# A change to a kernel

A Trainium2 kernel in raw Bass. Each change is traced through the code before it is run; then its result is given, and at the end why.

## The inputs

From the reference program:

~~~python
D_MODEL = 1024
BATCH = 1
SEQ = 1024
DEPTH = 1
DEC_BATCH = 8
DEC_SEQ = 1
PAST_LEN = 2048
PAGE_SIZE = 128
N_HEADS = 8
HEAD_DIM = 64
ATTN_WIDTH = N_HEADS * HEAD_DIM
IDX_HEADS = 4
IDX_DIM = 64
TOPK_MAX = 256
QUERY_BLOCK = 128
ROPE_THETA = 500000.0
ROPE_FRACTION = 4
CHUNK = 128
GMLP_GROUPS = 4
GMLP_WIDTH = D_MODEL // 2
N_GROUPS = 4
EXPERTS_PER_GROUP = 8
EXPERT_DIM = D_MODEL // 4
TOP_K_IN_GROUP = 2
LN_EPS = 1e-5
DEEPNORM_ALPHA = (2 * DEPTH) ** 0.25
DEEPNORM_BETA = (8 * DEPTH) ** -0.25
NEG_INF = -1e30
kernel_name = 'hybrid_dsa_gmlp_hmoe_decode_step'
~~~

The reference program's inputs, by name, type and shape:

~~~text
x_prompt: float32 [1, 1024, 1024]
x_sample: float32 [8, 1, 1024]
cache_k: float32 [160, 128, 8, 64]
cache_v: float32 [160, 128, 8, 64]
cache_kidx: float32 [160, 128, 64]
page_table: int32 [8, 16]
w_in: float32 [1024, 4932]
gate_bias: float32 [2, 1024]
ln_v_g: float32 [512]
ln_v_b: float32 [512]
w_spatial: float32 [4, 128, 128]
b_spatial: float32 [4, 128]
w_branch_a: float32 [512, 1024]
w_branch_b: float32 [512, 1024]
w_o: float32 [1024, 1024]
ln1_g: float32 [1024]
ln1_b: float32 [1024]
w_router_group: float32 [1024, 4]
b_router_group: float32 [4]
w_router_expert: float32 [4, 1024, 8]
b_router_expert: float32 [4, 8]
w_expert_gate: float32 [4, 8, 1024, 256]
w_expert_up: float32 [4, 8, 1024, 256]
w_expert_down: float32 [4, 8, 256, 1024]
ln2_g: float32 [1024]
ln2_b: float32 [1024]
~~~

## The kernel

This version passes the check below. Parts that the changes do not touch are left out, as marked.

~~~python
from contextlib import ExitStack
import numpy as np
import concourse.bass as bass
from concourse import mybir
F32 = mybir.dt.float32
BF16 = mybir.dt.bfloat16
I32 = mybir.dt.int32
U32 = mybir.dt.uint32
ALU = mybir.AluOpType
ACT = mybir.ActivationFunctionType
AX = mybir.AxisListType
P = 128
D = 1024
KC = D // P
SEQ = 1024
N_SAMPLE = 8
NT = SEQ // P
# ... lines 18 to 20 left out
HD = 64
AW = HEADS * HD
IDX_HEADS = 4
# ... lines 24 to 30 left out
GW = 512
# ... lines 32 to 40 left out
class Chain:
    def __init__(self, eng, sem, start=0):
        self.eng, self.sem, self.n = eng, sem, start
    def __call__(self, ins, wait=True):
        ins.then_inc(self.sem, 1)
# ... lines 46 to 51 stand in the diff
    FEW = 32
    with nc.cleanup_on_exit(), ExitStack() as ctx:
        def sb(name, shape, dt=F32):
            return ctx.enter_context(nc.sbuf_tensor(name, shape, dt))
# ... lines 56 to 62 stand in the diff
        qki = sb("qkiT", [P, 3, SEQ + N_SAMPLE])
        x_few = sb("x_few", [P, KC, FEW])
        z = [sb(f"z{j}", [P, ZW]) for j in range(2)]
# ... lines 66 to 71 left out
        table = sb("page_table", [1, N_SAMPLE * PAGES], I32)
        qi_diag = sb("qi_diag", [P, PAIRS * (BH + 2 * IDX_HEADS)])
# ... lines 74 to 80 stand in the diff
        FIRST_BANKS = (0, 1, 4, 5)
        w_in = [sem(f"w_in{k}") for k in range(KC)]
        x_in = [sem(f"x_in{t}") for t in range(NT)]
        few_in, rest_in, const_in, table_in = sem("x_few_in"), sem("x_rest_in"), sem("const_in"), sem("table_in")
        lower_in, upper_in = ([sem(f"kidx_{half}_in{j}") for j in range(2)] for half in ("lower", "upper"))
        early_in = sem("w_uv_early_in")
        few_cleared = sem("few_cleared")
        acc_full = sem("acc_full")
        acc_read = sem("acc_read")
# ... lines 90 to 100 left out
        few_scored = sem("few_scored")
        few_read = sem("few_score_read")
# ... lines 103 to 108 stand in the diff
        TURN_FEW, PICK, TURN_WI, OWN_DOT, SCORE, LAST_SCORE = (1, 0), (1, 1), (1, 2), (4, 3), (5, 0), (5, 1)
        AFTER_FEW = 4
        def chunk_no(t, c):
            return 1 + 3 * t + c
        block = ctx.enter_context(nc.Block())
        def load_pages(eng, i, odd):
            with eng.Fori(0, PAGES) as n:
                page = eng.value_load(table[0:1, bass.ds(n + (odd * PAIRS + i) * PAGES, 1)],
                                      min_val=0, max_val=ins["kidx_pool"].shape[0] - 1)
                eng.dma_start(kidx[i % 2][odd * HD:(odd + 1) * HD, bass.ds(n * P, P)],
# ... lines 119 to 130 left out
        def _(sp):
            def load_x(t):
                sp.dma_start(x_all[:, :, t * P:(t + 1) * P], ins["x_tiles"][t]).then_inc(x_in[t], 16)
            sp.dma_start(x_few[:], ins["x_tiles"][NT, :, :, 0:FEW]).then_inc(few_in, 16)
# ... lines 135 to 145 left out
            sp.dma_start(x_all[:, :, SEQ:], ins["x_tiles"][NT, :, :, 0:N_SAMPLE]).then_inc(rest_in, 16)
            sp.wait_ge(table_in, 16)
            sp.wait_ge(roped, 1)
            sp.dma_start(outs["k_all"][SEQ:, :], zs[FEW:FEW + N_SAMPLE, :]).then_inc(few_out, 16)
            sp.dma_start(outs["kidx_all"][SEQ:, :],
                         zs[2 * FEW:2 * FEW + N_SAMPLE, IDX_HEADS * HD:(IDX_HEADS + 1) * HD]).then_inc(few_out, 16)
            sp.dma_start(outs["v_all"][SEQ:, :], zs[3 * FEW:3 * FEW + N_SAMPLE, :]).then_inc(few_out, 16)
            for t in range(NT):
# ... lines 154 to 157 left out
                sp.wait_ge(acc_read, AFTER_FEW + 5 * t + 5)
# ... lines 159 to 163 left out
                if t == NT - 2:
                    sp.wait_ge(few_scored, 5)
                    for k in range(KC // 2):
                        sp.dma_start(keep["w_uv"](k), ins["w_uv"][:, k, :]).then_inc(early_in, 16)
            sp.wait_ge(acc_full, 1 + 4 * NT)
            for k in range(KC // 2, KC):
                sp.dma_start(keep["w_uv"](k), ins["w_uv"][:, k, :]).then_inc(keep["w_uv_in"][k], 16)
            for j in range(2):
                sp.wait_ge(stored[j], 48 * NT // 2)
            sp.wait_ge(few_out, 48)
            sp.wait_ge(rest_in, 16)
            sp.wait_ge(early_in, 16 * KC // 2)
        @block.tensor
        def _(pe):
# ... lines 178 to 196 left out
            def make(t, g):
                if g == 0:
                    pe.wait_ge(x_in[t], 16)
                pe.wait_ge(acc_read, AFTER_FEW + 5 * (t - 1) + (4, 5, 6, 7)[g])
# ... lines 201 to 211 left out
            def turn(t):
                pe.wait_ge(roped, t + 2)
                for c, heads in enumerate((range(2 * HEADS, ROPE_HEADS + 1, 2), range(0, HEADS, 2), range(HEADS, 2 * HEADS, 2))):
                    no = chunk_no(t, c)
                    if no >= 2:
                        pe.wait_ge(turned_read, no - 1)
# ... lines 218 to 221 left out
            def pick():
                pe.wait_ge(turned_read, 1)
                pe.wait_ge(acc_read, AFTER_FEW + 4)
                for h, to in ((h, to) for h in range(IDX_HEADS) for to in (0, HD)):
                    half = (h % 2) * HD
# ... lines 227 to 233 left out
            def few_dot(i):
                if i == 0:
                    pe.wait_ge(diag_ready, 4)
                    pe.wait_ge(acc_read, AFTER_FEW + 5)
# ... lines 238 to 249 left out
            def few_score(c):
                pe.wait_ge(few_rectified, 5)
                bank, width = (DOT + c, 512) if c < 4 else (DOT, 1)
                nc.tensor.matmul(ps[0:N_SAMPLE, bank, 0:width], wi_diag[:], relu_s[:, c * 512:c * 512 + width],
                                 start=True, stop=True).then_inc(few_scored, 1)
            def score_dots(n):
                t, p = units[n]
# ... lines 257 to 261 left out
                for c in range(0, width, 512):
                    c1 = min(width, c + 512)
                    for e in range(2):
                        mm = nc.tensor.matmul(ps[:, DOT + 2 * e + c // 512, 0:c1 - c],
                                              qki[e * HD:(e + 1) * HD, p, t * P:(t + 1) * P],
# ... lines 267 to 272 stand in the diff
                    make(t, g)
                    if (t, g) == TURN_FEW:
# ... lines 275 to 291 left out
                    if (t, g) in unit_at:
                        score_dots(unit_at[t, g])
# ... lines 294 to 299 stand in the diff
                act.wait_ge(acc_full, 1)
                act.wait_ge(few_cleared, 1)
                wide = W_QKVI - IDX0
                nc.scalar.copy(zs[:, 0:wide], ps[:, FEW_BANK, 0:wide]).then_inc(acc_read, 1)
                for rows in (slice(0, 2 * FEW), slice(3 * FEW, 4 * FEW)):
                    nc.scalar.copy(zs[rows, wide:], ps[rows, FEW_BANK, wide:AW]).then_inc(acc_read, 1)
                act.wait_ge(picked, 1)
                nc.scalar.mul(wi[0:N_SAMPLE, TILES - 1, :], ps[0:N_SAMPLE, WI_BANK, 0:IDX_HEADS],
                              HD ** -0.5 * IDX_HEADS ** -0.5).then_inc(acc_read, 1)
            def read(t, g):
                bank = FIRST_BANKS[g] if t == 0 else g % 2
# ... lines 311 to 316 left out
                if g < 2:
                    nc.scalar.copy(z[t % 2][:, g * AW:(g + 1) * AW], ps[:, bank, :]).then_inc(acc_read, 1)
                elif g == 2:
                    nc.scalar.copy(z[t % 2][:, 2 * AW:ROPE_HEADS * HD],
                                   ps[:, bank, 0:W_QKVI - IDX0 - IDX_HEADS]).then_inc(acc_read, 1)
                    nc.scalar.mul(wi[:, t, :], ps[:, bank, W_QKVI - IDX0 - IDX_HEADS:W_QKVI - IDX0],
                                  HD ** -0.5 * IDX_HEADS ** -0.5).then_inc(acc_read, 1)
                else:
                    nc.scalar.copy(vb[t % 2][:], ps[:, bank, :]).then_inc(acc_read, 1)
# ... lines 326 to 334 left out
            def read_score(c, n):
                act.wait_ge(few_scored, n)
                bank, width = (DOT + c, 512) if c < 4 else (DOT, 1)
                nc.scalar.copy(score_s[:, c * 512:c * 512 + width], ps[0:N_SAMPLE, bank, 0:width]).then_inc(few_read, 1)
# ... lines 339 to 341 left out
            for t in range(NT):
                for g in range(4):
# ... lines 344 to 352 left out
                    if (t, g) == SCORE:
                        for n, c in enumerate((4, 1, 2, 3)):
                            read_score(c, n + 1)
                    if (t, g) == LAST_SCORE:
                        read_score(0, 5)
                    if (t, g) in unit_at:
# ... lines 359 to 364 stand in the diff
            def rotate(rows, heads, t):
                x1, x2 = heads[:, :, 0:ROT_HALF], heads[:, :, ROT_HALF:2 * ROT_HALF]
# ... lines 367 to 375 left out
            def rotate_few():
                dve.wait_ge(acc_read, 3)
                rotate(slice(0, 3 * FEW), zs[0:3 * FEW, :].rearrange("p (h d) -> p h d", d=HD), TILES - 1)
                own = zs[2 * FEW:3 * FEW, :]
                nc.vector.tensor_copy(own[:, (IDX_HEADS + 1) * HD:(IDX_HEADS + 2) * HD],
                                      own[:, IDX_HEADS * HD:(IDX_HEADS + 1) * HD]).then_inc(roped, 1)
            def rotate_tile(t):
                dve.wait_ge(acc_read, AFTER_FEW + 5 * t + 3)
# ... lines 384 to 386 left out
            def read_few_turned():
                dve.wait_ge(turned_full, 1)
                piece = ps[:, TURN, :].rearrange("p (n q) -> p n q", q=P)
                step(nc.vector.tensor_copy(qT[:, :, SEQ:], piece[:, :, 0:N_SAMPLE]), wait=False)
                nc.vector.tensor_copy(qki[:, :, SEQ:], piece[:, 0:3, 2 * FEW:2 * FEW + N_SAMPLE]).then_inc(turned_read, 1)
            def read_turned(t):
                for c, (to, n) in enumerate(((qki, 3), (qT, 4), (kT, 4))):
                    no = chunk_no(t, c)
                    dve.wait_ge(turned_full, no + 1)
                    nc.vector.tensor_copy(to[:, :, t * P:(t + 1) * P],
                                          ps[:, TURN + no % 2, 0:n * P].rearrange("p (n q) -> p n q", q=P)).then_inc(turned_read, 1)
            def make_diagonals():
                dve.wait_ge(picked, 2)
                for odd, q0 in enumerate((0, HD)):
                    to = qi_diag[q0:q0 + HD, :].rearrange("p (i s) -> p i s", s=BH + 2 * IDX_HEADS)
                    own = ps[q0:q0 + HD, WI_BANK, 0:BH].rearrange("p (h i two) -> p two i h", h=IDX_HEADS, two=2)
                    step(nc.vector.tensor_copy(to[:, :, odd * IDX_HEADS:(odd + 1) * IDX_HEADS], own[:, odd]), wait=False)
# ... lines 404 to 406 left out
                dve.wait_ge(acc_read, AFTER_FEW)
                nc.vector.tensor_tensor(wi_rows[:], ident[0:N_SAMPLE, 0:N_SAMPLE].unsqueeze(2).to_broadcast(spread),
                                        wi[0:N_SAMPLE, TILES - 1:TILES, :].to_broadcast(spread), ALU.mult).then_inc(diag_ready, 1)
            def read_wi():
                dve.wait_ge(wi_turned, 1)
                nc.vector.tensor_copy(wi_diag[:], ps[0:BH, FEW_BANK, 0:N_SAMPLE]).then_inc(diag_ready, 1)
            def sum_heads(n):
                t, p = units[n]
                dve.wait_ge(acc_read, AFTER_FEW + 5 * t + 4)
# ... lines 416 to 451 left out
def wait_alone(eng, sem, value, idle):
    eng.wait_ge(sem, value)
    eng.sem_inc(idle, 1)
def staggered(eng, n, stages, par=2, loop=True):
    deep = max(d for d, _ in stages)
    def at(s, j, runs):
# ... lines 458 to 460 left out
    whole = (n - deep) // par if loop else 0
# ... lines 462 to 470 left out
PIECES = [(n * PIECE, PIECE) for n in range(3)]
def choose_keys_and_gate(nc, ins, outs, keep, scratch):
    with nc.cleanup_on_exit(), ExitStack() as ctx:
        def sb(name, shape, dt=F32):
            return ctx.enter_context(nc.sbuf_tensor(name, shape, dt))
        def sem(name):
            return nc.alloc_semaphore(name)
        ident, score, score_s = keep["ident"], keep["score"], keep["score_s"]
        x_all, front, w_uv = keep["x_all"], keep["front"], keep["w_uv"]
# ... lines 480 to 489 left out
        vb = [sb(f"vb{j}", [P, GW]) for j in range(2)]
        stat = [sb(f"stat{j}", [P, 4]) for j in range(2)]
        minus_half = sb("minus_half", [P, 1])
        ln_v = sb("ln_v", [P, 2, GW])
# ... lines 494 to 497 left out
        N_SEARCH = NT - TOPK // P + 1
# ... lines 499 to 510 left out
        waste = spare.bitcast(BF16)
        counted = spare[0:N_SAMPLE, 0:PAST]
        hot = [spare[:, PAST * j:PAST * (1 + j)].bitcast(BF16).rearrange("p (g n) -> p g n", g=PAGES)
# ... lines 514 to 524 stand in the diff
        uv_read = sem("uv_read")
        act_step = sem("act_step")
        few_step = sem("few_step")
# ... lines 528 to 533 left out
        gm_turned = sem("gm_turned")
        gm_read = sem("gm_read")
        w_gate_in = [sem(f"w_gate_in{j}") for j in range(2)]
# ... lines 537 to 543 stand in the diff
        place_turned = sem("place_turned")
        hot_ready = sem("hot_ready")
        hot_used = sem("hot_used")
        idle = [sem(f"idle{n}") for n in range(3)]
        block = ctx.enter_context(nc.Block())
        N_CONST = 11
        @block.sync
        def _(sp):
            for to, name in ((w_sp[:], "w_spatial_t"), (ln_v[:, 0, :], "ln_v_g"), (ln_v[:, 1, :], "ln_v_b"),
# ... lines 553 to 555 left out
                src = ins[name]
                sp.dma_start(to, src.to_broadcast([P, src.shape[1]]) if src.shape[0] == 1 else src).then_inc(const_in, 16)
# ... lines 558 to 571 stand in the diff
                    sp.wait_ge(gates_full, blk * 9 + 9)
                    sp.dma_start(w_gate[j], ins["w_gate"][bass.ds(blk + 2, 1)]).then_inc(w_gate_in[j], 16)
            with sp.Fori(0, KC // 2 - 1) as i:
                for j in range(2):
                    store(i * 2 + j, j, False)
            for j in range(2):
# ... lines 578 to 601 stand in the diff
                if i == 1:
                    pe.wait_ge(masked, 1)
                pe.wait_ge(normed, i + 1)
                pe.wait_ge(biased, i * GROUPS)
                for g in range(GROUPS):
                    mm = nc.tensor.matmul(ps[:, MIX, g * P:(g + 1) * P], w_sp[:, g, :], vb[i % 2][:, g * P:(g + 1) * P],
                                          start=True, stop=True)
                mm.then_inc(mixed, 1)
            def turn(i):
                n = P if i else N_SAMPLE
                pe.wait_ge(gated, i + 1)
                if i >= 1:
                    pe.wait_ge(gm_read, i)
# ... lines 615 to 621 stand in the diff
                    mix(i - 1)
                    turn(i - 2)
            def last_mix(at, which):
# ... lines 625 to 644 stand in the diff
                                mm = nc.tensor.matmul(ps[:, SETS[at % 2][which], 0:n],
# ... lines 646 to 653 stand in the diff
            def turn_places():
                pe.wait_ge(placed, 1)
                for g in range(PAGES):
                    nc.tensor.transpose(ps[:, MIX, g * N_SAMPLE:(g + 1) * N_SAMPLE], score_s[:, g * P:(g + 1) * P],
# ... lines 658 to 667 stand in the diff
                            mm = nc.tensor.matmul(ps[:, TURN, b * 4 + half * 2:b * 4 + half * 2 + 2],
# ... lines 669 to 683 stand in the diff
                act.wait_ge(few_step, 5)
                nc.scalar.mul(stats[:, 1:2], stats[:, 0:1], -1.0 / GW).then_inc(few_step, 1)
                act.wait_ge(few_step, 6)
                nc.scalar.activation(squares, v, ACT.Square, bias=stats[:, 1:2], accum_out=stats[:, 2:3]).then_inc(few_step, 1)
                act.wait_ge(few_step, 7)
# ... lines 689 to 699 stand in the diff
                act.wait_ge(act_step, t * 3 + 1)
                nc.scalar.mul(stat[j][:, 1:2], stat[j][:, 0:1], -1.0 / GW).then_inc(act_step, 1)
# ... lines 702 to 704 left out
                nc.scalar.activation(ps[:, V, :], ps[:, V, :], ACT.Square, bias=stat[j][:, 1:2],
                                     accum_out=stat[j][:, 2:3]).then_inc(uv_read, 1)
                act.wait_ge(uv_read, t * 2 + 2)
                nc.scalar.mul(stat[j][:, 2:3], stat[j][:, 2:3], 1.0 / GW).then_inc(act_step, 1)
            def read_mix(i):
# ... lines 710 to 715 left out
                for g in range(GROUPS):
# ... lines 717 to 720 left out
                    else:
                        op = nc.scalar.activation(mixb[:, c], ps[:, MIX, c], ACT.Identity, bias=b_sp[:, 0, g:g + 1])
                    op.then_inc(biased, 1)
            def read_turned(i):
                act.wait_ge(gm_turned, i + 1)
                n, at = (P, (i - 1) * P) if i else (N_SAMPLE, SEQ)
                nc.scalar.copy(gmT[:, :, at:at + n],
                               ps[:, TURN, :].rearrange("p (g q) -> p g q", q=P)[:, :, 0:n]).then_inc(gm_read, 1)
# ... lines 729 to 736 left out
            with act.Fori(0, KC // 2) as i:
                for j in range(2):
# ... lines 739 to 746 stand in the diff
                                                          bias=gate_bias[:, which, bass.ds(i * 2 + j, 1)])
                            else:
                                op = nc.scalar.copy(to, src)
                            op.then_inc(gates_read, 1)
        @block.gpsimd
        def _(pool):
# ... lines 753 to 755 left out
            def normalise(i):
# ... lines 757 to 759 left out
                if i == 0:
                    pool.wait_ge(few_step, 8)
# ... lines 762 to 776 left out
            gate_u(LAST)
            with pool.Fori(0, KC // 2) as i:
# ... lines 779 to 785 stand in the diff
        @block.vector
        def _(dve):
            step = Chain(dve, taken)
            V = nc.vector
            mine = [score[t][:] for t in range(TOPK // P, NT)] + [score_s[:]]
            def column(tile, g, dt=F32):
                return tile[0:mine[g].shape[0], g:g + 1].bitcast(dt)
            def count_all(compare):
                at = 0
                for g, s in enumerate(mine):
                    n, width = s.shape
                    at += width
                    V.tensor_scalar(waste[0:n, at - width:at], s, column(bound, g), None, compare, ALU.add,
# ... lines 799 to 809 left out
            with dve.Fori(0, 31) as r:
                done = r * per_round + step.n
                count_all(ALU.is_ge)
                wait_alone(dve, taken, done + N_SEARCH, idle[0])
                V.tensor_scalar(reached[:], number[:], float(TOPK), -1.0, ALU.is_ge, ALU.mult).then_inc(taken, 1)
                wait_alone(dve, taken, done + (N_SEARCH + 1), idle[0])
                V.scalar_tensor_tensor(found_bits[:], reached[:], bit[:], found_bits[:],
                                       ALU.bitwise_and, ALU.bitwise_or).then_inc(taken, 1)
                wait_alone(dve, taken, done + (N_SEARCH + 2), idle[0])
                V.tensor_scalar(bit[:], bit[:], 1, None, ALU.logical_shift_right).then_inc(taken, 1)
                wait_alone(dve, taken, done + (N_SEARCH + 3), idle[0])
                V.scalar_tensor_tensor(bound[:].bitcast(I32), found_bits[:], bit[:], flip[:],
                                       ALU.bitwise_or, ALU.bitwise_xor).then_inc(taken, 1)
                wait_alone(dve, taken, done + (N_SEARCH + 4), idle[0])
# ... lines 824 to 863 left out
def attend(nc, ins, outs, keep, scratch):
    SCALE = HD ** -0.5
    PAIRS = HEADS // 2
    n_qh = N_SAMPLE * HEADS
    with nc.cleanup_on_exit(), ExitStack() as ctx:
        def sb(name, shape, dt=F32):
            return ctx.enter_context(nc.sbuf_tensor(name, shape, dt))
        def sem(name):
            return nc.alloc_semaphore(name)
        ident, qT, kT, v, attnT = (keep[n] for n in ("ident", "qT", "kT", "v", "attnT"))
# ... lines 874 to 891 left out
        ps = ctx.enter_context(nc.psum_tensor("ps_attn", [P, 8, 512], F32))
        TURN, OUT, SHARE = 4, 6, 7
# ... lines 894 to 911 left out
        order = list(reversed(range(NT)))
        units = [(t, hp) for t in order for hp in range(PAIRS)]
        N = len(units)
        LAST = N + 2
        narrow = order.index(3) * PAIRS
        query_at = {narrow + 2 + b: b for b in range(N_SAMPLE)}
        MAX_AT, EXP_AT, PROBS_AT, TURN_AT, WEIGH_AT = (max(query_at) + n for n in (1, 2, 3, 4, 5))
        chunks = [(n, e, c) for n, (t, hp) in enumerate(units) for c in range(0, t + 1, 4) for e in range(2)]
        chunk_of = {key: i for i, key in enumerate(chunks)}
        by = ["act" if c == 0 and (units[n][0] >= 4 or e == 0) else "dve" for n, e, c in chunks]
        copies = [by[:i + 1].count(by[i]) for i in range(len(chunks))]
        def pieces(n, c):
            return min(4, units[n][0] + 1 - c)
        def wait_copied(eng, i):
            eng.wait_ge(copied[by[i]], copies[i])
        def k_of(b, half):
# ... lines 928 to 936 stand in the diff
            sp.dma_start(keep["w_a"][:], ins["w_a"]).then_inc(w_a_in, 16)
            sp.wait_ge(w_a_in, 16)
        @block.gpsimd
        def _(pool):
            def gather(to, name, b, arrived):
                for half in range(2):
                    pool.indirect_dma_start(out=to(b, half), out_offset=None, in_=ins[name],
                                            in_offset=bass.IndirectOffsetOnAxis(ap=rows[:, 2 * b + half:2 * b + half + 1], axis=0)
                                            ).then_inc(arrived, 16)
            def gather_own(to, name, b, arrived):
# ... lines 947 to 952 stand in the diff
            pool.wait_ge(own_ready, 1)
            pool.wait_ge(k_in, 32 * N_SAMPLE)
# ... lines 955 to 965 left out
        def _(pe):
            def make_logits(n):
                t, hp = units[n]
# ... lines 969 to 990 left out
            def weigh(n):
                t, hp = units[n]
                if hp == 0 and n > 0:
                    pe.wait_ge(out_read, order.index(t))
# ... lines 995 to 1003 left out
            def spread_shares(t):
                at = order.index(t)
                pe.wait_ge(inverted, at + 1)
                if at >= 1:
                    pe.wait_ge(shares_in, at)
# ... lines 1009 to 1073 left out
        def copy_chunk(eng, copy, who, n, c):
            for e in range(2):
                i = chunk_of[n, e, c]
                if by[i] == who:
                    if n >= 2:
                        eng.wait_ge(weighted, n - 1)
                    eng.wait_ge(turned, i + 1)
                    wide = pieces(n, c) * P
                    copy(probsT[n % 2][:, e, c * P:c * P + wide],
                         ps[:, TURN + i % 2, 0:wide]).then_inc(copied[who], 1)
        @block.scalar
        def _(act):
            for s in range(LAST):
                if 0 <= s - 1 < N:
                    copy_chunk(act, nc.scalar.copy, "act", s - 1, 0)
                if s < N:
                    t, hp = units[s]
                    for e in range(2):
                        act.wait_ge(masked, 2 * s + e + 1)
                        if hp == 0 and e == 0 and s >= 2 * PAIRS:
                            act.wait_ge(spread, order.index(t) - 1)
# ... lines 1095 to 1102 left out
                if s >= 2 and units[s - 2][1] == PAIRS - 1:
                    at = order.index(units[s - 2][0])
                    act.wait_ge(spread, at + 1)
                    if at >= 1:
                        act.wait_ge(out_read, at)
                    nc.scalar.copy(shares[:], ps[:, SHARE, :]).then_inc(shares_in, 1)
            for g in range(2):
                act.wait_ge(s_out, g + 1)
                nc.scalar.copy(product[g][:], ps[:, 1 + 2 * g, :]).then_inc(s_copied, 1)
# ... lines 1112 to 1117 stand in the diff
            dve.wait_ge(own_in, 16)
            nc.vector.tensor_tensor(own_row[0:1, :], own_f[:], own_b[:], ALU.add).then_inc(own_ready, 1)
            dve.wait_ge(const_in, 16)
            def sample_logits(b):
# ... lines 1122 to 1124 left out
                for half in range(2):
                    step(nc.vector.tensor_tensor(product[half][:], k_of(b, half),
                                                 ps[:, 1 + 2 * (b % 2), :], ALU.mult))
                    last = nc.vector.tensor_reduce(lg[:, half, b * HEADS:(b + 1) * HEADS],
                                                   product[half][:].rearrange("p (h d) -> p h d", d=HD), AX.X, ALU.add)
                    if half == 0:
# ... lines 1131 to 1145 left out
            def share_out(t):
                dve.wait_ge(weighted, (order.index(t) + 1) * PAIRS)
                dve.wait_ge(shares_in, order.index(t) + 1)
# ... lines 1149 to 1151 left out
            for s in range(LAST):
                if s < N:
                    t, hp = units[s]
                    mask = masks[t][:] if t >= TOPK // P else first[:, t * P:t * P + (t + 1) * P]
                    for e in range(2):
                        banks = ps[:, 2 * e:2 * e + 2, :].rearrange("p b c -> p (b c)")[:, 0:(t + 1) * P]
                        dve.wait_ge(logits, 2 * s + e + 1)
                        if s >= 2:
                            dve.wait_ge(turned, chunk_of[s - 2, e, units[s - 2][0] // 4 * 4] + 1)
# ... lines 1161 to 1187 left out
N_EXPERTS = 32
# ... lines 1189 to 1196 left out
def merge_and_route(nc, ins, outs, keep, scratch):
    with nc.cleanup_on_exit(), ExitStack() as ctx:
        def sb(name, shape, dt=F32):
            return ctx.enter_context(nc.sbuf_tensor(name, shape, dt))
        def sem(name):
            return nc.alloc_semaphore(name)
# ... lines 1203 to 1232 left out
        ps = ctx.enter_context(nc.psum_tensor("ps_merge", [P, 8, 512], F32))
# ... lines 1234 to 1256 left out
        units = [(blk, p) for p in range(len(PIECES)) for blk in range(KC)]
        tiles = [TILES - 1] + list(range(NT))
        FEW = 32
# ... lines 1260 to 1263 left out
        def _(sp):
            def load_gates(n):
                blk, p = units[n]
                c0, width = PIECES[p]
                for which, name in ((0, "gate_a"), (1, "merged_b")):
                    sp.dma_start(gates[n % 3][:, which, 0:width],
                                 scratch[name][blk, :, c0:c0 + width]).then_inc(gates_in[n % 3], 16)
# ... lines 1271 to 1322 left out
        def _(pe):
# ... lines 1324 to 1367 left out
            def rank(i):
                pe.wait_ge(picked, i + 1)
                to = ps[:, 3 + i % 2, 0:N_EXPERTS]
# ... lines 1371 to 1401 left out
        def _(dve):
# ... lines 1403 to 1406 left out
            for n, (blk, p) in enumerate(units):
                c0, width = PIECES[p]
                to = mergedT[:, blk, c0:c0 + width]
# ... lines 1410 to 1486 left out
def experts(nc, ins, outs, keep, scratch, chunk, loaded, tag):
    with nc.cleanup_on_exit(), ExitStack() as ctx:
        def sb(name, shape, dt=F32):
            return ctx.enter_context(nc.sbuf_tensor(f"{tag}_{name}", shape, dt))
        def sem(name):
            return nc.alloc_semaphore(f"{tag}_{name}")
# ... lines 1493 to 1502 left out
        ps = ctx.enter_context(nc.psum_tensor(f"{tag}_ps_experts", [P, 8, 512], F32))
# ... lines 1504 to 1687 left out
class Finish:
    def __init__(self, nc, outs, keep, scratch, sb, tag, ps, z):
        HALF = P // 2
        def sem(name):
            return nc.alloc_semaphore(f"{tag}_{name}")
# ... lines 1693 to 1786 left out
        V = nc.vector
        def vector_spread(dve):
# ... lines 1789 to 1793 left out
            for j in range(2):
                own, other = slice(j * HALF, (j + 1) * HALF), slice((1 - j) * HALF, (2 - j) * HALF)
                step(V.tensor_copy(mover[own, :, j], weights[own, j, 0:NT]), wait=False)
                step(V.tensor_copy(mover[other, :, j], ps[other, SWAP, SWAP0:SWAP0 + NT]))
            V.tensor_tensor(spread, both[:].unsqueeze(1).unsqueeze(1).to_broadcast([P, NT, 2, HALF]),
                            mover[:].unsqueeze(3).to_broadcast([P, NT, 2, HALF]), ALU.mult).then_inc(spread_ready, 1)
# ... lines 1800 to 1835 left out
def finish_again(nc, outs, keep, scratch):
    with nc.cleanup_on_exit(), ExitStack() as ctx:
        def sb(name, shape, dt=F32):
            return ctx.enter_context(nc.sbuf_tensor(f"again_{name}", shape, dt))
        ps = ctx.enter_context(nc.psum_tensor("ps_again", [P, 8, 512], F32))
# ... lines 1841 to 1872 left out
def build(nc, ins, outs, scratch):
    with ExitStack() as whole:
        def sb(name, shape, dt=F32, side="left", ctx=whole):
            return ctx.enter_context(nc.sbuf_tensor(name, shape, dt, side=side))
        keep = {"ident": sb("ident", [P, P])}
        with ExitStack() as mixer:
            early = sb("early", [P, 2 * PAST], ctx=mixer)
            keep["early"], keep["v"] = early, early[:].rearrange("p (t n) -> p t n", n=AW)
            for name, shape, dt in (("wi", [P, TILES, IDX_HEADS], F32), ("own_taken", [1, N_SAMPLE], F32),
                                    ("rows", [P, 2 * N_SAMPLE], U32), ("qT", [P, AW // P, SEQ + N_SAMPLE], F32),
                                    ("kT", [P, AW // P, SEQ + N_SAMPLE], F32)):
                keep[name] = sb(name, shape, dt, ctx=mixer)
            keep["score"] = [None] * (TOPK // P) + [sb(f"score{t}", [P, (t + 1) * P], ctx=mixer)
# ... lines 1886 to 1891 stand in the diff
                def w_uv(k):
# ... lines 1893 to 1898 stand in the diff
            keep["w_a"] = sb("w_a", [P, AW // P, D], side="right")
            attend(nc, ins, outs, keep, scratch)
        keep["w_gate_up"] = [sb(f"w_gate_up{j}", [P, KC, 2 * F], side="right") for j in range(W_AHEAD)]
        keep["w_down"] = [sb(f"w_down{j}", [P, F // P, D], side="right") for j in range(W_AHEAD)]
        keep["w_in"] = [whole.enter_context(nc.semaphore(f"w_in_expert{j}")) for j in range(W_BUFS)]
# ... lines 1904 to 1910 left out
        keep["f_const_in"] = whole.enter_context(nc.semaphore("f_const_in"))
# ... lines 1912 to 1914 left out
        experts(nc, ins, outs, keep, scratch, 0, loaded=W_AHEAD, tag="main")
# ... lines 1916 to 1920 left out
def layout(inp):
# ... lines 1922 to 1965 left out
    tile, half, q = number // P, number % P // (P // 2), number % (P // 2)
# ... lines 1967 to 1993 left out
~~~

## The check

Each version is built for the chip and then run in the instruction-level simulator with its race detector on. The run must end, and the outputs must be finite and agree with the reference within bounds. A version can fail by a data race, a semaphore race, a deadlock, NaN or inf, wrong values, a read of memory that it has not written, or a refusal by the build. The simulator fills memory that was never written with NaN and refuses most reads of bytes that still belong to an earlier tile.

## Change 1, to the kernel above

~~~diff
--- before.py
+++ after.py
@@ -46,6 +46,7 @@
         self.n = self.n + 1
         if wait:
             self.eng.wait_ge(self.sem, self.n)
+FEW_UV_BANK, QUARTER = 0, GW // 2
 def project_and_score(nc, ins, outs, keep):
     BH = N_SAMPLE * IDX_HEADS
     PAIRS = N_SAMPLE // 2
@@ -56,7 +57,7 @@
         def sem(name):
             return nc.alloc_semaphore(name)
         ident, wi, score, score_s, x_all, early = (keep[n] for n in ("ident", "wi", "score", "score_s", "x_all", "early"))
-        qT, kT = keep["qT"], keep["kT"]
+        qT, kT, w_uv, w_uv_in = (keep[n] for n in ("qT", "kT", "w_uv", "w_uv_in"))
         w = keep["front"][:, 0:KC * W_QKVI].rearrange("p (k n) -> p k n", k=KC)
         kidx = [early[:, j * PAST:(j + 1) * PAST] for j in range(2)]
         relu_s = early[0:BH, 0:PAST + 1]
@@ -74,7 +75,7 @@
         ki_own = sb("ki_own", [P, PAIRS])
         wi_rows = sb("wi_rows", [N_SAMPLE, N_SAMPLE, IDX_HEADS])
         wi_diag = sb("wi_diag", [BH, N_SAMPLE])
-        ps = ctx.enter_context(nc.psum_tensor("ps_front", [P, 8, 512], F32))
+        ps = keep["ps_mixer"]
         TURN, DOT = 2, 4
         FEW_BANK, WI_BANK = 6, 7
         cols = [(0, AW), (AW, 2 * AW), (IDX0, W_QKVI), (2 * AW, 3 * AW)]
@@ -103,6 +104,7 @@
         dots = sem("dots")
         rectified = sem("rectified")
         summed = sem("heads_summed")
+        few_uv_full = sem("few_uv_full")
         units = [(t, p) for t in range(TOPK // P, NT) for p in range(IDX_HEADS // 2)]
         unit_at = {(5 + (n + 2) // 4, (n + 2) % 4): n for n in range(len(units) - 2)}
         dots_at = {(1, 3): 0, (2, 2): 1, (3, 2): 2, (4, 2): 3}
@@ -267,6 +269,18 @@
                                               qki[e * HD:(e + 1) * HD, 2, c:c1], start=True, stop=True)
                         if c1 == width:
                             mm.then_inc(dots, 1)
+            def make_few_uv(ks):
+                for k in ks:
+                    if k == 0:
+                        pe.wait_ge(early_in, 16 * KC // 2)
+                        pe.wait_ge(acc_read, AFTER_FEW + 5 * (NT - 1) + 4)
+                    if k >= KC // 2:
+                        pe.wait_ge(w_uv_in[k], 16)
+                    for g in range(4):
+                        mm = nc.tensor.matmul(ps[g * FEW:g * FEW + N_SAMPLE, FEW_UV_BANK, 0:QUARTER], x_few[:, k, 0:N_SAMPLE],
+                                              w_uv(k)[:, g * QUARTER:(g + 1) * QUARTER], start=(k == 0), stop=(k == KC - 1))
+                if ks[-1] == KC - 1:
+                    mm.then_inc(few_uv_full, 1)
             first_tiles()
             for t in range(1, NT):
                 for g in range(4):
@@ -294,6 +308,7 @@
             turn(NT - 1)
             for n in range(len(units) - 2, len(units)):
                 score_dots(n)
+                make_few_uv(range(0, KC // 2) if n < len(units) - 1 else range(KC // 2, KC))
         @block.scalar
         def _(act):
             def read_first():
@@ -359,6 +374,7 @@
                         rectify(unit_at[t, g])
             for n in range(len(units) - 2, len(units)):
                 rectify(n)
+            act.wait_ge(few_uv_full, 1)
         @block.vector
         def _(dve):
             step = Chain(dve, dve_step)
@@ -514,11 +530,13 @@
                for j in range(2)]
         found = sb("found", [P, 2 * N_SAMPLE, 2])
         rows_f = sb("rows_f", [P, 2 * N_SAMPLE])
-        ps = ctx.enter_context(nc.psum_tensor("ps_gate", [P, 8, 512], F32))
-        U, V, MIX, TURN = 0, 1, 2, 3
-        FEW_BANK, FEW_SQUARES, FEW, QUARTER = 4, 5, 32, GW // 2
+        ps = keep["ps_mixer"]
+        U, V, MIX, TURN = (6, FEW_UV_BANK), 1, 2, 3
+        FEW_SQUARES, FEW = 5, 32
         LAST = TILES - 1
         SETS = ((4, 5, 6), (7, 0, 1))
+        def products(at):
+            return (1, 2, 0) if at == 5 else (0, 1, 2)
         const_in = sem("c_const_in")
         w_uv_in, v_in = keep["w_uv_in"], sem("v_back_in")
         uv_full = sem("uv_full")
@@ -537,7 +555,7 @@
         gates_full = sem("gates_full")
         gates_read = sem("gates_read")
         multiplied = sem("multiplied")
-        made_out = [sem(f"made_out{j}") for j in range(2)]
+        made_out = keep["made_out"]
         chunk_out = sem("chunk_out")
         taken = sem("taken")
         placed = sem("placed")
@@ -558,14 +576,16 @@
             sp.dma_start(w_gate[0], ins["w_gate"][0]).then_inc(w_gate_in[0], 16)
             sp.wait_ge(normed, 1)
             sp.dma_start(outs["chunk_v"], vb[0][0:N_SAMPLE, :]).then_inc(chunk_out, 16)
-            sp.wait_ge(uv_full, 1 + NT * 2)
+            sp.wait_ge(uv_full, NT * 2)
             sp.dma_start(w_gate[1], ins["w_gate"][1]).then_inc(w_gate_in[1], 16)
             sp.dma_start(keep["v"][:], outs["v_all"][0:SEQ, :].rearrange("(t p) n -> p t n", p=P)).then_inc(v_in, 16)
             def store(blk, j, last):
                 for p, (c0, n) in enumerate(PIECES):
                     at = j * 3 + p
                     sp.wait_ge(multiplied, (blk - j) * 3 + at + 1)
-                    for which, name in ((0, "gate_a"), (1, "merged_b")):
+                    for which, name in ((1, "merged_b"), (0, "gate_a")):
+                        if at == 5 and which == 0:
+                            sp.wait_ge(gates_read, (blk - j) * 9 + at * 3 + 9)
                         sp.dma_start(scratch[name][bass.ds(blk, 1), :, c0:c0 + n],
                                      made[at % 2][:, which, 0:n]).then_inc(made_out[at % 2], 16)
                 if not last:
@@ -578,24 +598,18 @@
                 store(KC - 2 + j, j, True)
             sp.wait_ge(chunk_out, 16)
             sp.wait_ge(v_in, 16)
-            for j in range(2):
-                sp.wait_ge(made_out[j], 32 * KC * 3 // 2)
         @block.tensor
         def _(pe):
-            def make_few():
-                for k in range(KC):
-                    if k >= KC // 2:
-                        pe.wait_ge(w_uv_in[k], 16)
-                    for g in range(4):
-                        mm = nc.tensor.matmul(ps[g * FEW:g * FEW + N_SAMPLE, FEW_BANK, 0:QUARTER], x_all[:, k, SEQ:SEQ + N_SAMPLE],
-                                              w_uv(k)[:, g * QUARTER:(g + 1) * QUARTER], start=(k == 0), stop=(k == KC - 1))
-                mm.then_inc(uv_full, 1)
             def make_uv(t):
-                for b in (U, V):
-                    if t >= 1:
-                        pe.wait_ge(uv_read, 2 * t - 1 + b)
+                if t == 1:
+                    pe.wait_ge(few_step, 4)
+                if t >= 2:
+                    pe.wait_ge(uv_read, 2 * t - 3)
+                for half, bank in enumerate((U[t % 2], V)):
+                    if half and t >= 1:
+                        pe.wait_ge(uv_read, 2 * t)
                     for k in range(KC):
-                        mm = nc.tensor.matmul(ps[:, b, :], x_all[:, k, t * P:(t + 1) * P], w_uv(k)[:, b * GW:(b + 1) * GW],
+                        mm = nc.tensor.matmul(ps[:, bank, :], x_all[:, k, t * P:(t + 1) * P], w_uv(k)[:, half * GW:(half + 1) * GW],
                                               start=(k == 0), stop=(k == KC - 1))
                     mm.then_inc(uv_full, 1)
             def mix(i):
@@ -615,7 +629,6 @@
                 for g in range(GROUPS):
                     mm = nc.tensor.transpose(ps[:, TURN, g * P:g * P + n], u[i % 2][0:n, g * P:(g + 1) * P], ident[0:n, 0:n])
                 mm.then_inc(gm_turned, 1)
-            make_few()
             for i in range(1, TILES):
                 make_uv(i - 1)
                 if i >= 2:
@@ -625,20 +638,21 @@
                 if (at, which) == (0, 2):
                     turn(LAST - 1)
                     mix(LAST)
+                    pe.wait_ge(uv_read, 2 * NT - 2)
                 if (at, which) == (1, 0):
                     turn(LAST)
                     pe.wait_ge(uv_read, 2 * NT)
                 if (at, which) == (2, 2):
                     pe.wait_ge(gm_read, TILES)
-            def make_gates(i, ahead=None, between=None):
+            def make_gates(i, ahead=None):
                 for j in range(2):
                     pe.wait_ge(w_gate_in[j], i * 16 + 16)
                     for p, (c0, n) in enumerate(PIECES):
                         at = j * 3 + p
-                        for which in range(3):
+                        for which in products(at):
                             if ahead:
                                 ahead(at, which)
-                            pe.wait_ge(gates_read, i * 18 + at * 3 + which + 1)
+                            pe.wait_ge(gates_read, i * 18 + at * 3 + products((at + 4) % 6).index(which) + 1)
                             chunks = KC if which < 2 else GROUPS
                             right = x_all if which < 2 else gmT
                             for k in range(chunks):
@@ -646,8 +660,6 @@
                                                       w_gate[j][:, which * KC + k, :], right[:, k, c0:c0 + n],
                                                       start=(k == 0), stop=(k == chunks - 1))
                             mm.then_inc(gates_full, 1)
-                        if between:
-                            between(at)
             make_gates(0, ahead=last_mix)
             with pe.Fori(1, KC // 2 - 1) as i:
                 make_gates(i)
@@ -658,10 +670,12 @@
                                         ident[0:N_SAMPLE, 0:N_SAMPLE])
                 nc.tensor.transpose(ps[0:1, MIX, 256:256 + N_SAMPLE], score_s[:, PAST:PAST + 1],
                                     ident[0:N_SAMPLE, 0:N_SAMPLE]).then_inc(place_turned, 1)
-            def find_rows(at):
-                if at == 1:
+            seek_at = {(3, 0): 0, (3, 1): 1, (3, 2): 2, (4, 1): 3, (4, 2): 4, (5, 1): 5, (5, 2): 6, (5, 0): 7}
+            def find_rows(at, which):
+                if (at, which) == (2, 1):
                     turn_places()
-                for b in ((), (), (0, 1), (2, 3), (4, 5), (6, 7))[at]:
+                if (at, which) in seek_at:
+                    b = seek_at[at, which]
                     pe.wait_ge(hot_ready, b + 1)
                     for half in range(2):
                         for g in range(PAGES):
@@ -669,15 +683,14 @@
                                                   hot[b % 2][:, g, half * P:(half + 1) * P],
                                                   ids[:, b, g, :], start=(g == 0), stop=(g == PAGES - 1))
                     mm.then_inc(hot_used, 1)
-            make_gates(KC // 2 - 1, between=find_rows)
+            make_gates(KC // 2 - 1, ahead=find_rows)
         @block.scalar
         def _(act):
             act.sem_inc(gates_read, 6)
             def read_few():
-                act.wait_ge(uv_full, 1)
                 for g, to in enumerate((u[0], u[0], vb[0], vb[0])):
                     c = slice(g % 2 * QUARTER, (g % 2 + 1) * QUARTER)
-                    nc.scalar.copy(to[0:N_SAMPLE, c], ps[g * FEW:g * FEW + N_SAMPLE, FEW_BANK, 0:QUARTER]).then_inc(few_step, 1)
+                    nc.scalar.copy(to[0:N_SAMPLE, c], ps[g * FEW:g * FEW + N_SAMPLE, FEW_UV_BANK, 0:QUARTER]).then_inc(few_step, 1)
                 squares, stats, v = ps[0:N_SAMPLE, FEW_SQUARES, :], stat[0][0:N_SAMPLE, :], vb[0][0:N_SAMPLE, :]
                 act.wait_ge(few_step, 4)
                 nc.scalar.activation(squares, v, ACT.Copy, accum_out=stats[:, 0:1]).then_inc(few_step, 1)
@@ -689,11 +702,11 @@
                 nc.scalar.mul(stats[:, 2:3], stats[:, 2:3], 1.0 / GW).then_inc(few_step, 1)
             def read_uv(i):
                 t, j = i - 1, i % 2
-                act.wait_ge(uv_full, 2 * t + 2)
+                act.wait_ge(uv_full, 2 * t + 1)
                 if i >= 2:
                     act.wait_ge(gm_turned, i - 1)
-                nc.scalar.copy(u[j][:], ps[:, U, :]).then_inc(uv_read, 1)
-                act.wait_ge(uv_full, 2 * t + 3)
+                nc.scalar.copy(u[j][:], ps[:, U[t % 2], :]).then_inc(uv_read, 1)
+                act.wait_ge(uv_full, 2 * t + 2)
                 if i == 2:
                     act.wait_ge(chunk_out, 16)
                 nc.scalar.activation(vb[j][:], ps[:, V, :], ACT.Copy, accum_out=stat[j][:, 0:1]).then_inc(act_step, 1)
@@ -739,8 +752,8 @@
                     for p, (c0, n) in enumerate(PIECES):
                         at = j * 3 + p
                         act.wait_ge(made_out[at % 2], i * 96 + at // 2 * 32)
-                        for which in range(3):
-                            wait_alone(act, gates_full, i * 18 + at * 3 + which + 1, idle[1])
+                        for no, which in enumerate(products(at)):
+                            wait_alone(act, gates_full, i * 18 + at * 3 + no + 1, idle[1])
                             src, to = ps[:, SETS[at % 2][which], 0:n], made[at % 2][:, which, 0:n]
                             if which < 2:
                                 op = nc.scalar.activation(to, src, ACT.Sigmoid,
@@ -779,7 +792,7 @@
                 for j in range(2):
                     for p, (c0, n) in enumerate(PIECES):
                         at = j * 3 + p
-                        pool.wait_ge(gates_read, i * 18 + at * 3 + 9)
+                        pool.wait_ge(gates_read, i * 18 + at * 3 + (8 if at == 5 else 9))
                         m = made[at % 2]
                         nc.gpsimd.tensor_tensor(m[:, 1, 0:n], m[:, 1, 0:n], m[:, 2, 0:n],
                                                 ALU.mult).then_inc(multiplied, 1)
@@ -928,9 +941,13 @@
             return k_half[b // (N_SAMPLE // 2)][:, 2 * (b % (N_SAMPLE // 2)) + half, :]
         def v_of(b, half):
             return v_sel[:, 2 * b + half, :]
+        def wait_for_gates_stored(eng):
+            for j in range(2):
+                eng.wait_ge(keep["made_out"][j], 32 * KC * 3 // 2)
         block = ctx.enter_context(nc.Block())
         @block.sync
         def _(sp):
+            wait_for_gates_stored(sp)
             sp.dma_start(first[:], ins["first_masks"]).then_inc(const_in, 16)
             sp.dma_start(own_b[:], ins["rank"][:, 0:N_SAMPLE]).then_inc(own_in, 16)
             sp.wait_ge(lg_ready, N_SAMPLE // 2)
@@ -947,6 +964,7 @@
                 pool.indirect_dma_start(out=to(b, 0)[0:2, :], out_offset=None, in_=outs[name],
                                         in_offset=bass.IndirectOffsetOnAxis(ap=own_row[:, b:b + 1], axis=0),
                                         bounds_check=SEQ + N_SAMPLE - 1, oob_is_err=False).then_inc(arrived, 16)
+            wait_for_gates_stored(pool)
             for b in range(N_SAMPLE):
                 pool.wait_ge(masked, 2 * b + 1)
                 gather(k_of, "cache_k", b, k_in)
@@ -1112,6 +1130,7 @@
         @block.vector
         def _(dve):
             step = Chain(dve, dve_step)
+            wait_for_gates_stored(dve)
             step(nc.vector.memset(own_row[:], 1 << 20))
             step(nc.vector.tensor_scalar(own_f[:], own_taken[:], -float(1 << 20), float((1 << 20) + SEQ - 1), ALU.mult, ALU.add))
             step(nc.vector.memset(probT_s[:, :, n_qh:], 0.0), wait=False)
@@ -1886,6 +1905,7 @@
                                                     for t in range(TOPK // P, NT)]
             keep["score_s"] = sb("score_s", [N_SAMPLE, PAST + 1], ctx=mixer)
             with nc.sbuf_tensor("x_all", [P, KC, SEQ + N_SAMPLE], F32, side="right") as keep["x_all"], \
+                    nc.psum_tensor("ps_mixer", [P, 8, 512], F32) as keep["ps_mixer"], \
                     nc.sbuf_tensor("front", [P, KC * W_QKVI], F32) as front:
                 keep["front"] = front
                 keep["w_uv_in"] = [whole.enter_context(nc.semaphore(f"w_uv_in{k}")) for k in range(KC)]
@@ -1893,6 +1913,7 @@
                     home = early if k < KC // 2 else front
                     return home[:, k % (KC // 2) * 2 * GW:(k % (KC // 2) + 1) * 2 * GW]
                 keep["w_uv"] = w_uv
+                keep["made_out"] = [whole.enter_context(nc.semaphore(f"made_out{j}")) for j in range(2)]
                 project_and_score(nc, ins, outs, keep)
                 choose_keys_and_gate(nc, ins, outs, keep, scratch)
             keep["attnT"] = sb("attnT", [P, AW // P, SEQ + N_SAMPLE], side="right")
~~~

### Trace

1. Hunks in order.
- Module constants `FEW_UV_BANK, QUARTER = 0, 256`.
- Front phase takes `w_uv`, `w_uv_in`; `ps_front` becomes `keep["ps_mixer"]`; new semaphore `few_uv_full`.
- New `make_few_uv`: four groups into bank 0, partitions 32g..32g+7, columns 0:256, from `x_few`; called after the last two `score_dots`.
- ACT ends the front block on `few_uv_full >= 1`.
- Gate phase: `ps_gate` becomes `ps_mixer`; U alternates banks (6, 0); `products(at)` reorders piece 5; `made_out` comes from `keep`.
- SP: `uv_full` wait 17 to 16; store order swapped, a `gates_read` wait added; final `made_out` waits removed.
- PE: `make_few` removed, `make_uv` waits rewritten, `uv_read >= 14` added in `last_mix`, `gates_read` index remapped, `find_rows` moved to `ahead`.
- ACT: `read_few` reads bank 0 without a wait; `uv_full` counts lowered by one; reads follow `products`.
- Pool waits 8 for piece 5.
- `attend`: SP, Pool, DVE wait for `made_out`.
- `build`: `ps_mixer`, `made_out` allocated.

2. `make_few_uv`, bank 0. Is the last front read of bank 0 done? For t >= 1 `read` uses bank `g % 2`, and it raises `acc_read` by 1, 1, 2, 1 per tile after 4. For t=7 the base is 39: g0 gives 40, g1 41, g2 (bank 0) 42 and 43, g3 44. The new wait is 4+35+4 = 43, which covers both g2 reads. The neighbouring dots use banks 4 to 7 and `turn` uses 2 and 3, so nothing else touches bank 0.
The groups start at partitions 0, 32, 64, 96. The Trainium skill, "PSUM — Partial Sum Buffer", says groups in different quadrants of one bank are independent, and each has `start` at k=0. All operands start at SBUF partition 0, so these are column tiles of one row group.
Operands: `x_few` loads `x_tiles[NT,:,:,0:FEW]`, whose first 8 columns equal the old `x_all[:, :, SEQ:]`. PE's wait on `few_in` is in left-out lines; PE consumes `x_few` earlier in the phase. `early_in >= 64` is all four loads. `w_uv_in[4..7]` are issued by SP after `acc_full >= 33`, which the `make` calls meet before the tail, so no cycle forms. SP's wait `few_scored >= 5` is met at t=5.

3. Handover. ACT waits `few_uv_full`, raised by the last matmul, and `read_few` follows in ACT's stream, so bank 0 is complete when read. The same tensor spans both phases, so the bytes are read under the name that wrote them. PE waited on `w_uv_in[4..7]` in the front phase, which replaces the waits lost with `make_few`. `ps_mixer` fills 8 banks and closes before `attend` allocates `ps_attn`.

4. `make_uv`. `uv_read` rises twice per tile: U copy to 2t+1, Square to 2t+2. `uv_full` is 2t+1 after U, 2t+2 after V; ACT's new waits match and the total 16 matches SP.
- t=0: U to bank 6, V to bank 1, clear of banks 0 and 5 which `read_few` uses.
- t=1: U to bank 0 after `few_step >= 4`, the four copies out of bank 0; V waits 2.
- t=2: bank 6 waits `uv_read >= 1`, U copy of t=0; V waits 4.
- t=7: bank 0 waits 11, U copy of t=5; V waits 14.
Each reuse is covered by the count of its previous reader.

5. First gates against U banks. (0,2) writes bank 6, last read as U of t=6 at count 13; the wait of 14 covers it. (1,0) waits 16 before banks 7, 0, 1. Can 14 be reached there? ACT's t=6 read is `read_uv(7)`, waiting `gm_turned >= 6`; the PE loop issues `turn(0..6)`, so yes. (0,0) and (0,1) write banks 4 and 5; bank 5's squares finish before `few_step` 8, which precedes `normed` 1 and `mix(1)`.

6. `gates_read` starts at 6; read number r of trip i (r = at*3+no) raises it to 18i+r+7. A bank's previous user is piece at-2, and `(at+4)%6` names it. Its read of `which` lands at 18i+(at-2)*3+index+7 = 18i+3at+index+1, the wait as written.
- at=1, i=1: previous is piece 5, order (1,2,0). which=0 has index 2, wait 24; the read is r=17 of trip 0, 17+7 = 24. which=1 waits 22, r=15 gives 22.
- at=5: previous is piece 3 in plain order; which=1 waits 18i+17, r=10 gives 17.
- i=0, at=1: waits 6, 4, 5, met by the initial 6.
ACT's `gates_full` index `no` follows PE's issue order, both from `products`.

7. Pool and stores. For at=5 the reads of which 1 and 2 give 18i+22 and 18i+23; Pool waits 15+8 = 23 and touches only columns 1 and 2. SP stores `merged_b` after `multiplied`, then waits `(blk-j)*9+24` = 18i+24, the read of which 0. For i=3 that is 78 = 6+72, the final count. For other pieces Pool waited for all three reads, so `multiplied` covers `gate_a`. ACT's `made_out` waits are whole multiples of 32; the next stores into a slot need ACT past that wait, so no later increment can meet it. The last total per slot is 12×32 = 384 = `32*KC*3//2`.

8. `find_rows`. `seek_at` holds b=0..7 once each, in issue order (3,0),(3,1),(3,2),(4,1),(4,2),(5,1),(5,2),(5,0), so `hot_ready` waits rise 1..8. `turn_places` at (2,1) precedes them all. Does it block earlier work? It waits `placed` from DVE; the DVE lines are left out, and PE formerly made the same wait only one product earlier. Banks 2 and 3 lie outside `SETS`, and each seek group completes between gate groups.

9. Removed waits. Stores of `made[0]` (at=4) and `made[1]` (at=5) may be in flight when the gate block ends and `made` is freed. Who writes those SBUF bytes in `attend`? SP, Pool and DVE wait first. ACT's first work waits `masked` from DVE, hence follows DVE's wait. PE writes PSUM only: the Trainium skill, "SBUF — State Buffer", gives it no SBUF write port. SP's `w_a` load follows its wait. `merge_and_route` reads scratch after `attend`, on SP, which waited for 384 on both. `made_out` is allocated on `whole`, outside the phase's own semaphores. What `cleanup_on_exit` does with DMAs still in flight is not in the printed lines, and the Trainium skill does not say; that holds equally for a semaphore allocated inside a nested `with`.

10. Weighing. The counts for `acc_read`, `uv_full`, `uv_read`, `gates_read` and `made_out` agree at first, middle and last trips, and no printed line yields a fault. The riskiest new access is the reuse in `attend` of `made`'s bytes under in-flight stores, closed by `wait_for_gates_stored` on SP, Pool and DVE and by `act.wait_ge(masked, ...)` for ACT. Next is the bank 0 read across the phase boundary, closed by `act.wait_ge(few_uv_full, 1)`. The residual risk is a race reported at the phase exit. The forecast is a pass.

Verdict before the run: it passes the check (chance of passing: 77 in 100).

### Result

The version passed the check. It also gave the right result on a Trainium2 chip.

## Why change 1 passed

A near version read memory that it had not written, or went out of bounds:

~~~text
RuntimeError: Attempt to read data for psum tensor ps_gate (id: 2) accessed memory that's potentially conflicting with
  - ps_front (line 78, 
~~~

From that version to this one:

~~~diff
--- before.py
+++ after.py
@@ -76,5 +76,5 @@
         wi_rows = sb("wi_rows", [N_SAMPLE, N_SAMPLE, IDX_HEADS])
         wi_diag = sb("wi_diag", [BH, N_SAMPLE])
-        ps = ctx.enter_context(nc.psum_tensor("ps_front", [P, 8, 512], F32))
+        ps = keep["ps_mixer"]
         TURN, DOT = 2, 4
         FEW_BANK, WI_BANK = 6, 7
@@ -531,5 +531,5 @@
         found = sb("found", [P, 2 * N_SAMPLE, 2])
         rows_f = sb("rows_f", [P, 2 * N_SAMPLE])
-        ps = ctx.enter_context(nc.psum_tensor("ps_gate", [P, 8, 512], F32))
+        ps = keep["ps_mixer"]
         U, V, MIX, TURN = (6, FEW_UV_BANK), 1, 2, 3
         FEW_SQUARES, FEW = 5, 32
@@ -1906,4 +1906,5 @@
             keep["score_s"] = sb("score_s", [N_SAMPLE, PAST + 1], ctx=mixer)
             with nc.sbuf_tensor("x_all", [P, KC, SEQ + N_SAMPLE], F32, side="right") as keep["x_all"], \
+                    nc.psum_tensor("ps_mixer", [P, 8, 512], F32) as keep["ps_mixer"], \
                     nc.sbuf_tensor("front", [P, KC * W_QKVI], F32) as front:
                 keep["front"] = front
~~~

The change moves the sample rows' u/v product into the front phase and leaves its result in PSUM across the phase boundary. `make_few_uv` writes `ps[g * FEW:g * FEW + N_SAMPLE, FEW_UV_BANK, 0:QUARTER]` in `project_and_score`, and `read_few` copies the same slice out in `choose_keys_and_gate` with no matmul of its own before it. That read is the likeliest place to break.

Two things hold it. Order: `act.wait_ge(few_uv_full, 1)` ends ACT's front stream, and the increment sits on the last matmul. Ownership: `build` opens `nc.psum_tensor("ps_mixer", [P, 8, 512], F32)` around both phases, and each takes `ps = keep["ps_mixer"]`, so the bytes are read under the tensor that wrote them.

The near version kept `ps_front` and `ps_gate` as two tensors of all 8 banks. Its message reports a read of `ps_gate` conflicting with `ps_front`. It names the tensors, not the instruction; likely this is `read_few` on bank 0, which was written only under `ps_front`. The rule comes from the message and from the description of the check: the simulator refuses most reads of bytes that still belong to an earlier tensor. The original kernel had both names safely because `make_few` wrote under `ps_gate` first. The near version on a chip: not run.

The trace in hindsight. The forecast was right. Step 3 decided it: "The same tensor spans both phases", with `act.wait_ge(few_uv_full, 1)` for order. Step 10 ranked this second, behind `made`; the near run failed here. Recounted, 43, 16, 13/14, 24, 23, 78 and 384 hold.

Step 8 is right in "only one product earlier". The old `between(1)` ran after product (1,2); the new call runs before (2,1), with product (2,0) between them, one product, so that count stands.

Left-out lines carried step 2 (`few_in`), step 5 (`few_step` to `normed`) and step 8 (`placed`). The pass settles, for the checker, the doubt in step 9 about `cleanup_on_exit` with stores in flight.

To carry over. When a PSUM result is produced in one phase and read in the next, check that one PSUM tensor is allocated around both phases and used by both, and that the read is ordered after the last matmul, as here by `act.wait_ge(few_uv_full, 1)`.
